# A change to a kernel

A Trainium2 kernel in raw Bass. Each change is traced through the code before it is run; then its result is given, and at the end why.

## The inputs

From the reference program:

~~~python
D_MODEL = 1024
BATCH = 1
SEQ = 512
DEPTH = 2
GRID_W = 64
CTX_LEN = 256
HA = 4
DA = 64
HB = 8
NOPE_B = 64
ROPE_B = 32
V_B = 64
Q_RANK = 256
KV_RANK = 128
HC = 8
KVC = 2
G_C = HC // KVC
DC = 64
WINDOW = 128
BRANCH_W = 512
N_BRANCH = 3
Q_BLOCK = 128
D_FF = 2816
CONV_W = 3
ROPE_BASE = 10000.0
EPS = 1e-6
NEG_INF = -1e30
N_MOD = 6
MLA_SCALE = (NOPE_B + ROPE_B) ** -0.5
IN_WIDTHS = (HA * 2 * DA, HA * 2 * DA, HA * 2 * DA, Q_RANK, KV_RANK, ROPE_B, HC * DC, KVC * DC, KVC * DC)
IN_SPLITS = tuple(int(v) for v in np.cumsum(IN_WIDTHS)[:-1])
N_IN = int(sum(IN_WIDTHS))
MIX_WIDTH = D_MODEL
SSD_HEADS = 8
SSD_HEAD_DIM = 64
SSD_INNER = SSD_HEADS * SSD_HEAD_DIM
SSD_GROUPS = 2
SSD_STATE = 128
SSD_CONV = 4
SSD_CHUNK = 256
SSD_XBC = SSD_INNER + 2 * SSD_GROUPS * SSD_STATE
SC_HEADS = 4
SC_HEAD_DIM = 64
SC_WIDTH = SC_HEADS * SC_HEAD_DIM
SC_CONV = 3
NSA_HEADS = 4
NSA_HEAD_DIM = 64
NSA_WIDTH = NSA_HEADS * NSA_HEAD_DIM
NSA_KV = NSA_HEAD_DIM
CMP_BLOCK = 32
NEG = -1e30
def setup_inputs(seed=0):
    out = dict(first_inputs(seed))
    for name, value in second_inputs(seed + 1).items():
        if name != "x":
            out[name + "_2"] = value
    return out
def setup_inputs(seed=0):
    import zlib
    import numpy as np
    out = dict(_drawn_inputs(seed))
    spreads = {}
    factors = {'g_norm1': 8.0,
     'lam': 5.02,
     'g_diff': 8.0,
     'g_cq': 8.0,
     'g_ckv': 8.0,
     'sink': 8.0,
     'b_gate': 8.0,
     'g_norm2': 3.742,
     'conv_b': 3.916,
     'ssd_d_2': 5.028,
     'ssd_norm_w_2': 3.178,
     'cmp_k_pos_2': 64.0,
     'cmp_v_pos_2': 29.553,
     'ffn_norm_w_2': 3.112,
     'ffn_conv_b_2': 3.179,
     'final_norm_w_2': 8.738,
     'cmp_k_w1_2': 3.162,
     'cmp_k_w2_2': 3.18}
    for name, (base, spread) in spreads.items():
        noise = np.random.default_rng([zlib.crc32(name.encode()), seed]).standard_normal(out[name].shape)
        drawn = base * np.exp(spread * noise) if base else spread * noise
        out[name] = jnp.asarray(drawn.astype(out[name].dtype))
    for name, factor in factors.items():
        out[name] = (out[name] * factor).astype(out[name].dtype)
    return out
~~~

## The kernel

This version passes the check below. Parts that the changes do not touch are left out, as marked.

~~~python
from contextlib import ExitStack, nullcontext
import numpy as np
import concourse.bass as bass
from concourse import mybir
F32 = mybir.dt.float32
F32R = mybir.dt.float32r
ALU = mybir.AluOpType
ACT = mybir.ActivationFunctionType
AX = mybir.AxisListType
P = 128
D = 1024
KT = D // P
LAT, CTX = 512, 256
T = CTX + LAT
LATC, CTXC = (CTX, T), (0, CTX)
# ... lines 16 to 27 left out
        self.sem, self.base = sem, 0
# ... lines 29 to 32 left out
def column(v):
    return np.ascontiguousarray(np.asarray(v).reshape(-1, P).T)
# ... lines 35 to 48 left out
class Core:
    def __init__(self, nc, ctx, inp, out, sources, small_at, tables_at):
# ... lines 51 to 55 left out
        self.stream = with_ctx.sbuf("residual_stream", P, KT, T)
        self.ring = with_ctx.sbuf("weight_ring", P, RING, SLOT)
        self.probs = with_ctx.sbuf("probs", P, 4, T)
# ... lines 59 to 65 left out
        self.tables = self.turned = self.ada_ring = self.cond = self.scratch = self.splits = None
        self.ada_sources = []
        self.psum = ctx.enter_context(nc.psum_tensor("banks", [P, 8, BANK], F32))
# ... lines 69 to 94 left out
        self.max_ready = signal("max_ready")
        self.exp_ready = signal("exp_ready")
        self.probs_ready = signal("probs_ready")
        self.probs_turned = signal("probs_turned")
        self.turned_copied = signal("turned_copied")
        self.output_ready = signal("output_ready")
        self.output_stored = signal("output_stored")
# ... lines 102 to 135 left out
        at, width = self.tables_at[name]
        return self.tables[:, at:at + width]
    def vec(self, name):
        at, width = self.small_at[name]
# ... lines 140 to 153 left out
    def ends(self, **raised):
        for name, n in raised.items():
            self.signals[name].stage_ends(n)
def prepare(k):
    nc = k.nc
    lams = k.probs[:, 1, 0:DEPTH * 4 * 64].rearrange("p (a b c) -> p a b c", a=DEPTH, b=4)
    with nc.Block() as block:
# ... lines 161 to 168 left out
        def _(dve):
# ... lines 170 to 174 left out
            for l in range(DEPTH):
                for pair in range(2):
                    dve.tensor_tensor(k.probs[:, 0, 64 * (2 * l + pair):64 * (2 * l + pair) + 64],
                                      lams[:, l, 2 * pair, :], lams[:, l, 2 * pair + 1, :],
# ... lines 179 to 181 left out
                              AX.X, ALU.add).then_inc(k.prep_vector.sem, 1)
            dve.wait_ge(*k.prep_scalar(1))
            for l in range(DEPTH):
                dve.tensor_scalar(k.scalars[:, 8 + l:9 + l], k.scalars[:, 5 + 2 * l:6 + 2 * l],
                                  k.scalars[:, 4 + 2 * l:5 + 2 * l], -LAM_INIT[l],
                                  ALU.subtract, ALU.add).then_inc(k.prep_vector.sem, 1)
                dve.tensor_scalar(k.scalars[:, 10 + l:11 + l], k.vec(f"g_diff{l}"), 1.0 - LAM_INIT[l], None,
                                  ALU.mult).then_inc(k.prep_vector.sem, 1)
                dve.tensor_scalar(k.scalars[:, 16 + 8 * l:24 + 8 * l], k.vec(f"sink{l}"), -1.0, None,
                                  ALU.mult).then_inc(k.prep_vector.sem, 1)
            dve.memset(k.scalars[:, 12:13], EPS).then_inc(k.prep_vector.sem, 1)
            dve.memset(k.head_squares[:, :], 1.0)
            dve.memset(k.mods[:, DEPTH - 1, ADA_FIRST:48, 1:2], 0.0)
        @block.scalar
        def _(act):
            act.wait_ge(*k.prep_loaded(4 * 16))
            act.activation(k.cond, k.cond, ACT.Silu)
            act.wait_ge(*k.prep_vector(5))
            act.activation(k.scalars[:, 4:8], k.scalars[:, 0:4], ACT.Exp).then_inc(k.prep_scalar.sem, 1)
    k.ends(prep_loaded=64, prep_vector=12, prep_scalar=1, taps_added=16, hidden_ready=16,
           product_stored=16, gate_product=16)
def modulation_tile(k, dve, n, ring_at, done, slots):
    l, tile = divmod(n, 48)
    dve.wait_ge(k.ada_landed[ring_at % ADA_RING], 16 * (ring_at // ADA_RING + 1))
    for s in range(modulated_streams(n)):
        if done >= slots:
            dve.wait_ge(*k.modulated(done - slots + 1))
        at = D * (done % slots)
        dve.scalar_tensor_tensor(k.scratch[:, at:at + D], k.ada_ring[:, ring_at % ADA_RING, :], 1.0, k.cond[:, s, :],
# ... lines 211 to 214 left out
def add_modulation_bias(k, dve, l, a, b, streams, done):
    dve.wait_ge(*k.modulated(done))
    bias = k.vec(f"b_ada{l}")[:, a:b].unsqueeze(2).to_broadcast([P, b - a, streams])
# ... lines 218 to 223 left out
        at = ring_at + n - first
# ... lines 225 to 228 left out
def modulated_gains(k, dve, l, which):
    at = 8 + 24 * which
    gain = k.vec(f"g_norm{which + 1}{l}").unsqueeze(2).to_broadcast([P, KT, 2])
    dve.scalar_tensor_tensor(k.gains[:, which, :, :], k.mods[:, l, at:at + 8, :], 1.0, gain,
                             ALU.add, ALU.mult).then_inc(k.gains_ready.sem, 1)
def norm(k, groups, dim, ranges, split=None, modulation=None, summed=False, ahead=0, block=None):
    nc = k.nc
    flat = [(g, i, tile) for g, group in enumerate(groups) for i, tile in enumerate(group)]
    dims = dim if isinstance(dim, list) else [dim] * len(groups)
    ranges_of = ranges if isinstance(ranges[0], list) else [ranges] * len(groups)
    before = [sum(len(ranges_of[h]) for h in range(g)) for g in range(len(groups) + 1)]
    tiles_before = [sum(len(ranges_of[h]) * len(groups[h]) for h in range(g)) for g in range(len(groups) + 1)]
    R = len(ranges_of[0])
    shifted = flat[0][2][3] is not None
    def sums(g, s):
        return SQUARES_BANK if summed else 4 * (g % 2) + s
    going_on = block is not None
    tile_ready = k.normed_ready if going_on else k.low_ready
    with nullcontext(block) if going_on else nc.Block() as block:
# ... lines 248 to 251 left out
        def _(act):
            n = 0
            for t in range(len(groups) + 1):
                for src, _, _, _ in () if summed or t == len(groups) else groups[t]:
# ... lines 256 to 264 left out
                if not summed:
                    act.wait_ge(*k.squares_summed(sum(len(group) for group in groups[:g + 1])))
                if g >= 1:
                    act.wait_ge(*k.inverse_ready(before[g]))
                for s, (a, b, _) in enumerate(ranges_of[g]):
                    act.activation(k.probs[:, 2, a:b], k.psum[:, sums(g, s), 0:b - a], ACT.Sqrt,
# ... lines 271 to 286 left out
        def _(pe):
            n = 0
            for g, group in enumerate(() if summed else groups):
                if g >= 2:
                    pe.wait_ge(*k.deviation_ready(before[g - 1]))
                for i in range(len(group)):
                    pe.wait_ge(*k.squares_ready(n + 1))
                    for s, (a, b, _) in enumerate(ranges_of[g]):
                        last = pe.matmul(k.psum[:, sums(g, s), 0:b - a], k.table("ones"),
# ... lines 296 to 299 left out
        def _(dve):
            if modulation:
                modulated_gains(k, dve, *modulation)
            for g, group in enumerate(groups):
                for s, (a, b, _) in enumerate(ranges_of[g]):
                    dve.wait_ge(*k.deviation_ready(before[g] + s + 1))
# ... lines 306 to 308 left out
                dve.wait_ge(*k.inverse_ready(before[g + 1]))
# ... lines 310 to 315 left out
            for q, (_, _, (_, dst, _, _)) in enumerate(flat if split else ()):
                dve.wait_ge(*k.high_ready(ahead + q + 1))
                high = split[0][q].bitcast(F32)
                if shifted:
                    rest = dve.scalar_tensor_tensor(split[1][q], dst, flat[q][2][3](ranges_of[0][0][2]), high,
                                                    ALU.add, ALU.subtract)
                else:
                    rest = dve.tensor_tensor(split[1][q], dst, high, ALU.subtract)
                rest.then_inc(tile_ready.sem, 1)
    squares = 0 if summed else len(flat)
    k.ends(squares_ready=squares, squares_summed=squares, deviation_ready=before[-1],
           inverse_ready=before[-1], scaled_ready=tiles_before[-1],
# ... lines 328 to 330 left out
def stream_norm(k, l, which, target, ranges, split=None, columns=(0, T), summed=False, ahead=0, block=None):
# ... lines 332 to 336 left out
def triple(stationary, moving):
    return [(stationary[0], moving[0]), (stationary[0], moving[1]), (stationary[1], moving[0])]
def split_tiles(k, block, sources, highs, lows):
# ... lines 340 to 348 left out
    def _(dve):
        for n, (source, high, low) in enumerate(zip(sources, highs, lows)):
            dve.wait_ge(*k.high_ready(n + 2))
            dve.tensor_tensor(low, source, high.bitcast(F32), ALU.subtract).then_inc(k.normed_ready.sem, 1)
    k.ends(high_ready=len(sources), normed_ready=len(sources))
def split_high(k, act, n0, panel, width, busy):
    act.wait_ge(*k.landed(n0 + panel))
    if busy is not None:
# ... lines 357 to 359 left out
def split_low(k, dve, n0, r, width, ready):
    s = (n0 + r) % RING
    dve.wait_ge(*ready)
    dve.tensor_tensor(k.splits[1][:, s, 0:width], k.ring[:, s, 0:width],
                      k.splits[0][:, s, 0:width].bitcast(F32), ALU.subtract).then_inc(k.low_ready.sem, 1)
# ... lines 365 to 374 left out
def split_parts(k, n0, r, at, width=P):
# ... lines 376 to 380 left out
def project_inputs(k, l, context, mixed, highs, lows, keys, values, latents, window_keys, window_values):
# ... lines 382 to 384 left out
    targets = ([latents[:, c, :] for c in range(4)] + [keys[:, h, :] for h in range(4)]
               + [mixed[:, h, :] for h in range(4)] + [window_keys] + [mixed[:, 8 + r, :] for r in range(4)]
# ... lines 387 to 389 left out
    scaled = lambda c: keys[:, c % 4, :]
# ... lines 391 to 401 left out
    with nc.Block() as block:
# ... lines 403 to 413 left out
        def _(pe):
# ... lines 415 to 422 left out
            def swap(q):
# ... lines 424 to 429 left out
                pe.matmul(swap_bank(q), k.table(f"swap_{table(q)}"), targets[q][:, CTX:T], start=True,
# ... lines 431 to 477 left out
        def _(pool):
            if ada:
                load_modulations(k, pool, 0, ada, 0)
            for q in ROTATED:
# ... lines 482 to 487 left out
                pool.tensor_tensor(k.probs[:, 0, 0:LAT], targets[q][:, CTX:T], k.table(f"cos_{table(q)}"),
                                   ALU.mult).then_inc(k.cosine_part.sem, 1)
        @block.scalar
        def _(act):
# ... lines 492 to 497 left out
            def square_latent(n):
# ... lines 499 to 502 left out
                act.activation(k.probs[:, 1 if n == 1 else 3, lo:T], latents[:, n, lo:T], ACT.Square).then_inc(
# ... lines 504 to 556 left out
        def _(dve):
# ... lines 558 to 566 left out
            def low_chunk(c):
                for s, (a, b) in enumerate(columns):
                    dve.wait_ge(*k.rounded_ready(2 * c + s + 1))
                    dve.scalar_tensor_tensor(lows[:, c, a:b], scaled(c)[:, a:b], k.mods[:, l, c, s:s + 1],
                                             highs[:, c, a:b].bitcast(F32), ALU.add, ALU.subtract).then_inc(
# ... lines 572 to 582 left out
            def rotate(q):
                i, rows = q - ROPE_KEY, targets[q][:, CTX:T]
# ... lines 585 to 626 left out
    k.ends(constants_loaded=16, squares_ready=KT + 3, squares_summed=KT + 2, deviation_ready=2 + latent_sums,
# ... lines 628 to 631 left out
    if ada:
        k.ends(modulated=k.rows_done, tokens_loaded=16)
def project_latents(k, l, context, mixed, keys, values, latents, rope_queries, squares):
# ... lines 635 to 638 left out
    inverse = k.head_inverse
    scratch = k.turned
    gain = k.scalars[:, 10 + l:11 + l]
    lo = 0 if context else 2
    jobs = [(0, 512 + m * P, queried, rope_queries[:, m, :]) for m in range(2)]
    jobs += [(0, m * P, queried, mixed[:, 4 + m, :]) for m in range(4)]
    jobs += [(1, m * P, columns, keys[:, m, :]) for m in range(4)]
# ... lines 646 to 649 left out
    with nc.Block() as block:
# ... lines 651 to 661 left out
        def _(pe):
# ... lines 663 to 681 left out
            def finish_head(h):
# ... lines 683 to 685 left out
                for block_ in range(lo, 6):
                    at = block_ * P
                    out = k.psum[:, 7, at:at + P] if block_ < 2 else k.psum[:, 6, at - CTX:at - CTX + P]
                    last = pe.matmul(out, mixed[:, h, at:at + P], k.probs[:, h, at:at + P], start=True, stop=True)
                last.then_inc(k.head_turned.sem, 1)
            def swap(m):
                pe.wait_ge(*k.product_stored(m + 1))
                pe.matmul(k.psum[:, 4 + m, :], k.table("swap_32"), rope_queries[:, m, CTX:T], start=True,
# ... lines 694 to 713 left out
        def _(pool):
            for m in range(2):
                pool.wait_ge(*k.product_stored(m + 1))
                pool.tensor_tensor(scratch[:, 2 * m, 0:LAT], rope_queries[:, m, CTX:T], k.table("cos_32"),
                                   ALU.mult).then_inc(k.cosine_part.sem, 1)
        @block.scalar
        def _(act):
            act.activation(inverse[:, :], squares[:, :], ACT.Sqrt, bias=k.scalars[:, 12:13],
# ... lines 722 to 732 left out
        def _(dve):
            def spread(h):
                at = 6 * h
                view = k.probs[:, h, :].rearrange("p (a b) -> p a b", b=P)
                ident = k.table("ident").unsqueeze(1).to_broadcast([P, 6, P])
                dve.tensor_tensor(view, ident, inverse[:, at:at + 6].unsqueeze(2).to_broadcast([P, 6, P]),
                                  ALU.mult).then_inc(k.diagonal_ready.sem, 1)
            def rotate(m):
                dve.wait_ge(*k.rope_swapped(m + 1))
                dve.tensor_tensor(scratch[:, 2 * m + 1, 0:LAT], k.psum[:, 4 + m, :], k.table("sin_32"),
# ... lines 743 to 745 left out
                dve.tensor_tensor(rope_queries[:, m, CTX:T], scratch[:, 2 * m, 0:LAT], scratch[:, 2 * m + 1, 0:LAT],
                                  ALU.add)
            def store_head(h):
                dve.wait_ge(*k.head_turned(h + 1))
                for s, (a, b) in enumerate(queried):
                    dve.tensor_scalar(mixed[:, h, a:b], k.psum[:, 6 + s, 0:b - a], gain, None, ALU.mult).then_inc(
                        k.head_stored.sem, 1)
            dve.wait_ge(*k.deviation_ready(1))
            dve.reciprocal(inverse[:, :], inverse[:, :]).then_inc(k.inverse_ready.sem, 1)
            dve.wait_ge(*k.inverse_ready(1))
            for h in range(4):
                spread(h)
            rotate(0)
            store_head(0)
            rotate(1)
            for h in range(1, 4):
                store_head(h)
# ... lines 763 to 769 stand in the diff
    per = 1 if combined else 2
    slots = len(turned)
    groups = [sum(step["last"] for step in steps[:t]) for t in range(U)]
    sums = k.scalars[:, 32:36]
    biases, sinks, inverses = (k.scalars[:, 36 + 4 * i:40 + 4 * i] for i in range(3))
# ... lines 775 to 802 stand in the diff
                n = per * t + j
                pe.wait_ge(*k.probs_ready(n + 1))
                if n >= 1:
                    pe.wait_ge(*k.turned_copied(n))
                for c, size in chunks(steps[t]):
                    last = pe.transpose(turning()[0:size, c * P:(c + 1) * P],
                                        k.probs[:, (2 * t + j) % 4, c * P:c * P + size], k.table("ident"))
                last.then_inc(k.probs_turned.sem, 1)
            def weigh(t):
                step = steps[t]
                pe.wait_ge(*k.turned_copied(per * (t + 1)))
                if step["first"] and groups[t] >= 2:
                    pe.wait_ge(*k.output_stored(groups[t] - 1))
                parts = chunks(step)
                for c, size in parts:
                    for j in range(per):
                        weights = turned[(per * t + j) % slots][0:size, c * P:(c + 1) * P]
                        operands = (weights, step["values"][0][c]) if combined else (step["values"][j][c], weights)
                        out = result(t) if combined else result(t)[64 * j:64 * j + 64, :]
                        last = pe.matmul(out, *operands, start=(step["first"] and c == 0),
                                         stop=(step["last"] and c == len(parts) - 1))
# ... lines 824 to 838 stand in the diff
        def _(dve):
            linked = 0
            def link(instruction):
                nonlocal linked
                linked += 1
                instruction.then_inc(k.vector_link.sem, 1)
                dve.wait_ge(*k.vector_link(linked))
            def maximum(t, j):
                m, step = 2 * t + j, steps[t]
                bias, sink = one(biases, m), step["sink"]
                dve.wait_ge(*k.scores_ready(m + 1))
                if step["mask"] is not None:
                    if t >= 2:
                        dve.wait_ge(*k.probs_turned(per * (t - 2) + min(j, per - 1) + 1))
                    dve.tensor_tensor_reduce(k.probs[:, m % 4, 0:step["keys"]], scores(m, step["keys"]),
                                             step["mask"], -1.0, 3e38 if sink is None else sink[j][1],
                                             ALU.add, ALU.min, accum_out=bias).then_inc(k.max_ready.sem, 1)
                elif sink is None:
                    dve.tensor_reduce(bias, scores(m, step["keys"]), AX.X, ALU.max, negate=True).then_inc(
                        k.max_ready.sem, 1)
                else:
                    link(dve.tensor_reduce(bias, scores(m, step["keys"]), AX.X, ALU.max, negate=True))
                    dve.tensor_tensor(bias, bias, sink[j][1], ALU.min).then_inc(k.max_ready.sem, 1)
            def normalise(t, j):
                m, step = 2 * t + j, steps[t]
                p, total, inverse = k.probs[:, m % 4, 0:step["keys"]], one(sums, m), one(inverses, m)
                dve.wait_ge(*k.exp_ready(m + 1))
                if step["sink"] is not None:
                    link(dve.tensor_tensor(total, total, one(sinks, m), ALU.add))
                if step["keep"] is not None:
                    link(dve.scalar_tensor_tensor(p, p, 1.0, step["keep"], ALU.mult, ALU.mult, accum_out=total))
# ... lines 870 to 881 stand in the diff
                else:
                    dve.tensor_scalar(p, p, inverse, None, ALU.mult).then_inc(k.probs_ready.sem, 1)
# ... lines 884 to 905 stand in the diff
            def exponential(t, j):
                m, step = 2 * t + j, steps[t]
                p, bias = k.probs[:, m % 4, 0:step["keys"]], one(biases, m)
                act.wait_ge(*k.max_ready(m + 1))
                if step["sink"] is not None:
                    act.activation(one(sinks, m), step["sink"][j][0], ACT.Exp, bias=bias)
                if step["mask"] is not None:
                    act.activation(p, p, ACT.Exp, bias=bias, scale=-1.0, accum_out=one(sums, m)).then_inc(
                        k.exp_ready.sem, 1)
                else:
                    if t >= 2:
                        act.wait_ge(*k.probs_turned(per * (t - 2) + min(j, per - 1) + 1))
                    act.activation(p, scores(m, step["keys"]), ACT.Exp, bias=bias,
                                   accum_out=one(sums, m)).then_inc(k.exp_ready.sem, 1)
            def copy(t, j):
                n, rows, width = per * t + j, min(P, steps[t]["keys"]), len(chunks(steps[t])) * P
                act.wait_ge(*k.probs_turned(n + 1))
                if n >= slots:
                    act.wait_ge(*k.output_ready((n - slots) // per + 1))
                act.activation(turned[n % slots][0:rows, 0:width], turning()[0:rows, 0:width],
                               ACT.Copy).then_inc(k.turned_copied.sem, 1)
            def square(t):
                act.wait_ge(*k.output_stored(t + 1))
                if t >= 12:
                    act.wait_ge(*k.squares_ready(t - 11))
# ... lines 931 to 949 stand in the diff
                square(t)
    k.ends(scores_ready=2 * U, max_ready=2 * U, exp_ready=2 * U, probs_ready=per * U, probs_turned=per * U,
           turned_copied=per * U, output_ready=U, output_stored=sum(step["last"] for step in steps),
           vector_link=k.linked, squares_ready=0 if scratch is None else U)
def merge(k, block, l, mixed, highs, lows, merged, context, ada):
    nc, count = k.nc, 24
    @block.scalar
    def _(act):
# ... lines 958 to 973 left out
    before = (-2, 0, 1, 3, 5, 6)
# ... lines 975 to 992 left out
    def _(pe):
        with pe.Fori(0, count // 6) as i:
            for q in range(6):
                branch = q % 3
                pe.wait_ge(*k.low_ready(i * 6 + (q + 1)))
                pe.wait_ge(*k.gate_product(i * (10 * R) + before[q] * R))
                for region, (a, b) in regions:
# ... lines 1000 to 1004 left out
                    for c in range(4):
                        last = pe.matmul(part, k.slot(n0 + q)[:, (KT + c) * P:(KT + c + 1) * P],
                                         mixed[:, 4 * branch + c, a:b], start=(c == 0), stop=(c == 3))
                    last.then_inc(k.product_ready.sem, 1)
    @block.scalar
    def _(act):
        for n in range(count):
# ... lines 1012 to 1014 left out
            for region, (a, b) in regions:
                act.wait_ge(*k.product_ready(n * R + region + 1))
                act.wait_ge(*k.gate_product(i * (10 * R) + before[q] * R))
# ... lines 1018 to 1021 left out
    def _(dve):
        modulated = tiles = 0
        def modulate_until(end):
            nonlocal modulated, tiles
            while tiles < end:
# ... lines 1027 to 1067 left out
    k.ends(product_ready=R * count, gates_ready=R * count, gate_product=R * 40, high_ready=count,
           low_ready=count, modulated=k.modulated_count, prep_loaded=16 if ada else 0,
           prep_scalar=1 if ada else 0)
def add_product(k, highs, lows, kt, halves, regions, scale, squares, block):
# ... lines 1072 to 1078 left out
    first, end = regions[0][0]
    n = end - first
# ... lines 1081 to 1139 left out
    def _(act):
        squared = 0
        def square():
# ... lines 1143 to 1146 left out
            act.activation(squared_tiles[:, squared % 2 if squared else 2, 0:n], k.stream[:, squared, first:end],
# ... lines 1148 to 1157 left out
    def _(dve):
        def body(i, final):
            for r in range(body_tiles):
# ... lines 1161 to 1165 left out
                for region, ((a, b), _, which) in enumerate(regions):
                    dve.wait_ge(*k.product_ready(i * panels_per_body + (r + 1) * halves))
                    factor = 1.0
                    if scale is not None:
# ... lines 1170 to 1177 left out
    k.ends(product_ready=count, product_stored=R * tiles, high_ready=count, low_ready=count,
           squares_ready=tiles if squares else 0, squares_added=tiles - 2 if squares else 0)
def ffn_up(k, block, highs, lows, hidden_highs, hidden_lows, n, weights, biases, causal):
# ... lines 1181 to 1187 left out
    def sums(r, half):
# ... lines 1189 to 1202 left out
    def _(pe):
        with pe.Fori(0, FF_TILES // 2) as i:
            for r in range(2):
                for half in range(2):
# ... lines 1207 to 1209 left out
                    for c in range(KT):
                        if r + half == 0:
                            pe.wait_ge(*k.normed_ready(c + 1 - KT))
                        for j, (w, x) in enumerate(triple(split_parts(k, n0, half, c * P),
                                                          (highs[:, c, :], lows[:, c, :]))):
                            last = pe.matmul(sums(r, half), w, x, start=(c + j == 0),
# ... lines 1216 to 1218 left out
    def _(act):
# ... lines 1220 to 1222 left out
        for f in range(FF_TILES):
            r = f % 2
            for half in range(2):
# ... lines 1226 to 1233 left out
                act.activation(buffer(r, half), sums(r, half), ACT.Identity, bias=biases[:, at:at + 1],
# ... lines 1235 to 1241 left out
    def _(dve):
        def low_hidden(f, r):
# ... lines 1244 to 1246 left out
            dve.tensor_tensor(low, buffer(r, 0), high.bitcast(F32), ALU.subtract).then_inc(k.roped.sem, 1)
        def tile(f, r, last):
# ... lines 1249 to 1254 left out
            for o, (tap, shift) in enumerate(others):
                if o:
                    dve.wait_ge(*k.taps_added(f * 4 + 2))
                for half in range(2):
                    s = sums(r, half)
# ... lines 1260 to 1279 left out
    k.ends(product_ready=count, high_ready=count, low_ready=count, centre_ready=2 * FF_TILES,
           taps_added=4 * FF_TILES, gated_ready=FF_TILES, hidden_ready=FF_TILES, shifted_ready=FF_TILES,
           roped=FF_TILES)
def feed_forward(k, columns, stream, normalise, conv, scale, causal, squares):
    a, b = columns
    n = b - a
    with ExitStack() as ctx:
# ... lines 1287 to 1289 left out
        with k.nc.Block() as block:
            with ExitStack() as inner:
                target = Scope(k, inner).sbuf("normed", P, KT, n)
                normalise(target, [highs[:, c, :] for c in range(KT)], [lows[:, c, :] for c in range(KT)], block)
# ... lines 1294 to 1300 left out
def step(maps, keys, values, out, mask=None, keep=None, sink=None, gate=None, subtract=None, first=True,
         last=True, square=None):
    return dict(maps=maps, keys=keys, values=values, out=out, mask=mask, keep=keep, sink=sink, gate=gate,
                subtract=subtract, first=first, last=last, square=square)
def segments(query, keys, a, b, begins=True, ends=True):
    return [(at - a, min(at + BANK, b) - a, query, keys[:, at:min(at + BANK, b)], begins, ends)
            for at in range(a, b, BANK)]
def first_model_layer(k, l):
    context = l < DEPTH - 1
    ada = 2 * 48 - ADA_FIRST if l == 0 else 0
    with ExitStack() as outer:
        scope = Scope(k, outer)
        mixed = scope.sbuf("mixed", P, 12, T)
        highs, lows = (scope.sbuf(f"normed_{part}", P, KT, T, dtype=F32R) for part in ("high", "low"))
        with ExitStack() as inner:
            mix_branches(k, l, Scope(k, inner), mixed, highs, lows, context)
        with ExitStack() as inner:
            scope = Scope(k, inner)
            merged = scope.sbuf("merged", P, KT, T)
            take_split_ring(k, scope, KT * P)
            if ada:
                k.ada_ring = scope.sbuf("modulation_ring", P, ADA_RING, D)
                k.cond = scope.sbuf("condition", P, 2, D)[:, :, :]
                k.scratch = scope.sbuf("modulation_scratch", P, D)[:, :]
            a, b = (0, T) if context else LATC
            with k.nc.Block() as block:
                merge(k, block, l, mixed, highs, lows, merged, context, ada)
# ... lines 1328 to 1338 left out
def mix_branches(k, l, scope, mixed, highs, lows, context):
    window_keys = scope.sbuf("window_keys", P, T)
    window_values = scope.sbuf("window_values", P, 6, P)
    keys = scope.sbuf("keys", P, 4, T)
    values = scope.sbuf("values", P, 6, 512)
    latents = scope.sbuf("latents", P, 4, T)
    k.tables = scope.sbuf("tables", P, k.inp["tables"].shape[1])
    squares = k.head_squares
    if l == 0:
        k.ada_ring = latents.rearrange("p a b -> p (a b)").rearrange("p (a b) -> p a b", b=D)
        k.cond = values.rearrange("p a b -> p (a b)")[:, 0:2 * D].rearrange("p (a b) -> p a b", a=2)
        k.scratch = keys.rearrange("p a b -> p (a b)")
        prepare(k)
    with ExitStack() as ctx:
        take_split_ring(k, Scope(k, ctx), KT * P)
        project_inputs(k, l, context, mixed, highs, lows, keys, values, latents, window_keys[:, :], window_values)
    rope_queries = scope.sbuf("rope_queries", P, 2, T)
    k.turned = scope.sbuf("probs_turned", P, 4, T)
    turned = [k.turned[:, s, :] for s in range(4)]
    q_tiles = [(CTX + P * i, T) for i in range(4)] + ([(P * i, CTX) for i in range(2)] if context else [])
    halves = [slice(64 * j, 64 * j + 64) for j in range(2)]
    steps = []
    for h in range(4):
        for at, end in q_tiles:
            maps = [segments(mixed[rows, h, at:at + P], keys[rows, h, :], 0, end) for rows in halves]
# ... lines 1364 to 1370 stand in the diff
        for at, end in q_tiles:
            maps = []
            for j, rows in enumerate(halves):
                turn = slice(64 * j + 32 * (pair % 2), 64 * j + 32 * (pair % 2) + 32)
                maps.append(segments(mixed[rows, 4 + pair, at:at + P], keys[rows, pair, :], 0, end, ends=False)
                            + segments(rope_queries[turn, pair // 2, at:at + P], latents[turn, 3, :], 0, end,
                                       begins=False))
# ... lines 1378 to 1384 stand in the diff
        for n in range(4):
            at = CTX + P * n
            tokens = ([1 + n] if n > 0 else []) + [0, 1, 2 + n] + ([3 + n] if n < 3 else [])
            width = P * len(tokens)
            mask = wide[:, 0 if n > 0 else P:5 * P if n < 3 else 4 * P]
            maps = []
            for rows in halves:
                query = mixed[rows, 8 + r, at:at + P]
# ... lines 1393 to 1396 left out
                    for part in ((BANK - place, size - BANK + place) if place < BANK < place + size else (size,)):
                        parts.append((place, place + part, query, window_keys[rows, source:source + part], True, True))
                        place, source = place + part, source + part
                maps.append(parts)
            steps.append(step(maps, width, [[window_values[:, t, rows] for t in tokens] for rows in halves],
                              mixed[:, 8 + r, at:at + P], mask=mask, sink=sink))
        for n in range(2 if context else 0):
            at = P * n
# ... lines 1405 to 1411 stand in the diff
WITH_HEADS = 5 + CONVOLVED
LAST_JOB = WITH_HEADS + 11
def second_branches(k, l, tile, highs, lows, normalise):
    nc = k.nc
    mixed = tile[:, 0:8, :]
    b_tiles, c_tiles, x, z, xdt, cb = (tile[:, a:b, :] for a, b in ((8, 10), (10, 12), (12, 16), (16, 20), (20, 24),
                                                                   (24, 32)))
    step_rows, total = tile[:, 32, :], tile[0:8, 33, :]
# ... lines 1420 to 1423 left out
    both, q, ks, kw = tile[:, 35, :], tile[:, 36:38, :], tile[:, 38, :], tile[:, 39, :]
    values = tile[:, 33, :].rearrange("p (a b) -> p a b", b=P)
    gathered = xdt.rearrange("p a b -> p (a b)").rearrange("p (a b) -> p a b", b=32)
    short = [mixed[:, 6, :], mixed[:, 7, :], tile[:, 8, :], tile[:, 9, :], tile[:, 10, :], tile[:, 11, :]]
    places = [None, 12, 13, 14, 15, 8, 9, 10, 11, 16, 17, 18, 19]
    targets = [tile[:, place, :] if place else None for place in places]
    targets += short + [both, q[:, 0, :], q[:, 1, :], ks, kw, mixed[:, 7, :]]
# ... lines 1431 to 1433 left out
    rope_scratch = k.turned[:, :, :].rearrange("p a b -> p (a b)").rearrange("p (a b) -> p a b", b=LAT)
# ... lines 1435 to 1441 left out
    def turned(r):
# ... lines 1443 to 1447 left out
    with nc.Block() as block:
        normalise(block)
# ... lines 1450 to 1462 left out
        def _(pe):
# ... lines 1464 to 1507 left out
            def weigh_head(h):
                rows = slice(64 * (h % 2), 64 * (h % 2) + 64)
                if h >= 4 and h % 2 == 0:
                    pe.wait_ge(*k.output_stored(h - 3))
# ... lines 1512 to 1517 left out
            def swap(r):
                pe.wait_ge(*turned(r))
# ... lines 1520 to 1542 left out
            def turn_values():
                pe.wait_ge(*stored(LAST_JOB))
                for t in range(4):
                    last = pe.transpose(k.psum[:, 4, t * P:(t + 1) * P], mixed[:, 7, t * P:(t + 1) * P],
# ... lines 1547 to 1582 left out
        def _(act):
# ... lines 1584 to 1653 left out
            for c in range(4):
                act.wait_ge(*k.output_stored(2 * c + 2))
                act.activation(k.probs[:, c, 0:LAT], mixed[:, c, :], ACT.Square).then_inc(k.squares_ready.sem, 1)
# ... lines 1657 to 1669 left out
        def _(pool):
# ... lines 1671 to 1682 left out
            for r, (source, rows) in enumerate(turns):
                pool.wait_ge(*turned(r))
# ... lines 1685 to 1689 left out
        def _(dve):
            linked = 0
            def link(instruction):
                nonlocal linked
                linked += 1
                instruction.then_inc(k.vector_link.sem, 1)
                dve.wait_ge(*k.vector_link(linked))
# ... lines 1697 to 1708 left out
            def finish_pair(m):
                dve.wait_ge(*k.output_ready(8 * (m + 1)))
                dve.scalar_tensor_tensor(mixed[:, m, :], x[:, m, :], k.vec(f"ssd_d{l}")[:, m:m + 1], pair_bank(m),
                                         ALU.mult, ALU.add).then_inc(k.output_stored.sem, 1)
                dve.wait_ge(*k.output_stored(2 * m + 1))
                dve.tensor_tensor(mixed[:, m, :], mixed[:, m, :], z[:, m, :], ALU.mult).then_inc(
                    k.output_stored.sem, 1)
            def convolve(m):
                weights = k.vec(f"sc_conv{l}").rearrange("p (a b) -> p a b", a=3)
                u, y = short[4 + m], mixed[:, 4 + m, :]
                dve.wait_ge(*stored(WITH_HEADS + 4 + m))
                link(dve.tensor_tensor(u, short[2 + m], u, ALU.mult))
                link(dve.tensor_scalar(y, u, weights[:, 2, m:m + 1], None, ALU.mult))
                for shift in (1, 2):
                    link(dve.scalar_tensor_tensor(y[:, shift:LAT], u[:, 0:LAT - shift], weights[:, 2 - shift, m:m + 1],
# ... lines 1724 to 1736 left out
            def gather():
# ... lines 1738 to 1742 left out
                for part in range(2):
                    rows = slice(64 * part, 64 * part + 64)
                    for half in range(2):
                        pos = k.vec(f"cmp_pos{l}")[rows, 16 * half:16 * half + 16].unsqueeze(1).to_broadcast(
# ... lines 1747 to 1754 left out
            link(dve.tensor_scalar(r1, r0, -1.0, None, ALU.mult))
# ... lines 1756 to 1761 left out
            link(dve.tensor_scalar(r3, r1, -1.0, None, ALU.add))
            link(dve.tensor_scalar(r5, r3, 1e-30, None, ALU.max))
            link(dve.reciprocal(r5, r5))
# ... lines 1765 to 1767 left out
            link(dve.tensor_tensor(r4, r4, r5, ALU.mult))
            link(dve.tensor_tensor(r4, r4, r2, ALU.mult))
            link(dve.scalar_tensor_tensor(r3, r3, 0.0, r2, ALU.is_equal, ALU.mult))
            link(dve.tensor_tensor(r4, r4, r3, ALU.add))
            link(dve.scalar_tensor_tensor(r0, r0, 0.0, r4, ALU.max, ALU.add))
            next_low(3)
            taps(2)
            link(dve.tensor_scalar(r1, r0, k.scalars[0:8, 13:14], -1.0, ALU.mult, ALU.mult))
            link(dve.memset(r2, 1.0))
# ... lines 1777 to 1783 left out
            for t in range(4):
                dve.wait_ge(*k.swapped_ready(t + 1))
                dt = columns[:, 16 * t:16 * t + 8].unsqueeze(2).to_broadcast([P, 8, 64])
# ... lines 1787 to 1791 left out
            for h in range(HEADS):
                dve.wait_ge(*k.scores_ready(h + 1))
                for j in range(4):
# ... lines 1795 to 1797 left out
                    dve.tensor_scalar(k.probs[:, n % 4, j * P:LAT], select_bank(h)[:, j * P:LAT],
                                      columns[:, 16 * j + 8 + h:16 * j + 9 + h], 0.0, ALU.subtract,
# ... lines 1800 to 1818 left out
            for c in range(4):
                dve.scalar_tensor_tensor(mixed[:, c, :], mixed[:, c, :], k.vec(f"ssd_norm{l}")[:, c:c + 1],
# ... lines 1821 to 1823 left out
    k.ends(product_ready=jobs, product_stored=jobs - CONVOLVED, high_ready=jobs, low_ready=jobs,
# ... lines 1825 to 1827 left out
           output_stored=8, rope_swapped=5, cosine_part=5, sine_part=5, roped=5, blocks_landed=64, blocks_gathered=5,
           block_product=3, block_gated=2, squares_ready=4, squares_summed=1, deviation_ready=1, inverse_ready=1,
           vector_link=k.linked)
    steps = []
    for pair in range(2):
        halves = [slice(64 * j, 64 * j + 64) for j in range(2)]
        for n in range(4):
            query = [q[rows, pair, n * P:(n + 1) * P] for rows in halves]
            out = mixed[:, 6 + pair, n * P:(n + 1) * P]
            end = P * (n + 1)
            gate = [[gates[:, 12 * n + 3 * h + j:12 * n + 3 * h + j + 1] for h in (2 * pair, 2 * pair + 1)]
                    for j in range(3)]
            steps.append(step([[(0, 31, query[j], cmp_keys[halves[j], :], True, True)] for j in range(2)], 31, [[cmp_values]] * 2,
                              out, mask=k.table("cmp_add")[:, 31 * n:31 * n + 31],
                              keep=k.table("cmp_keep")[:, 31 * n:31 * n + 31], gate=gate[0], last=False))
            for j, keys in enumerate((ks, kw)):
# ... lines 1844 to 1850 stand in the diff
         summed=summed, ahead=ahead, block=block)
def load_constants(k, target, name):
    with k.nc.Block() as block:
        @block.sync
        def _(sp):
            sp.dma_start(target, k.inp[name]).then_inc(k.constants_loaded.sem, 16)
    k.ends(constants_loaded=16)
def second_model_layer(k, l):
    with ExitStack() as ctx:
# ... lines 1860 to 1863 left out
        k.turned = scope.sbuf("probs_turned", P, 2, T)
# ... lines 1865 to 1876 left out
def store_result(k):
    with k.nc.Block() as block:
        @block.sync
        def _(sp):
            sp.dma_start(k.out.rearrange("(c p) t -> p c t", p=P), k.stream[:, :, CTX:T]).then_inc(
                k.result_stored.sem, 16)
            sp.wait_ge(*k.result_stored(16))
def build(nc, inp, out, sources, small_at, tables_at, tables_at_2, stop=None):
    with ExitStack() as ctx:
        k = Core(nc, ctx, inp, out, sources, small_at, tables_at)
        k.rope_columns = (CTX, T)
# ... lines 1888 to 1890 left out
        plain_norm(k, k.vec("g_final"), k.stream[:, :, CTX:T])
# ... lines 1892 to 1894 left out
        plain_norm(k, k.vec("final_norm"), k.stream[:, :, CTX:T])
# ... lines 1896 to 1899 left out
        at, half = f % dim, dim // 2
# ... lines 1901 to 1905 left out
def rotation(angles, dim):
    index = np.arange(P) % (dim // 2)
    return np.cos(angles).T[index].astype(np.float32), np.sin(angles).T[index].astype(np.float32)
# ... lines 1909 to 1915 left out
    at, where = 0, {}
# ... lines 1917 to 1957 left out
def lay_out(a):
# ... lines 1959 to 1962 left out
    for l in range(DEPTH):
        arrays[f"ada_{l}"] = np.ascontiguousarray(a["w_ada"][l].T).reshape(48, P, D)
# ... lines 1965 to 1976 left out
        turned = uq[:, :, 64:].reshape(256, 2, 2, 2, 32).transpose(0, 1, 3, 2, 4)
        add(f"uq_{l}", panels(np.concatenate([uq[:, :, 0:64].reshape(256, 512), turned.reshape(256, 256)], axis=1),
# ... lines 1979 to 1993 left out
    for l in range(DEPTH):
# ... lines 1995 to 2005 left out
        small.append((f"cmp_pos{l}", np.concatenate([b["cmp_k_pos"].T, b["cmp_v_pos"].T], axis=0)))
# ... lines 2007 to 2035 left out
    arrays["tokens"] = np.ascontiguousarray(tokens.T.reshape(KT, P, T).transpose(1, 0, 2))
    return arrays, order, small_at, tables_at, tables_at_2
def kernel(**inputs):
# ... lines 2039 to 2049 left out
    return np.ascontiguousarray(got.results[0]["out_0"].T)[None]
~~~

## The check

Each version is built for the chip and then run in the instruction-level simulator with its race detector on. The run must end, and the outputs must be finite and agree with the reference within bounds. A version can fail by a data race, a semaphore race, a deadlock, NaN or inf, wrong values, a read of memory that it has not written, or a refusal by the build. The simulator fills memory that was never written with NaN and refuses most reads of bytes that still belong to an earlier tile.

## Change 1, to the kernel above

~~~diff
--- before.py
+++ after.py
@@ -763,7 +763,7 @@
     k.ends(deviation_ready=1, inverse_ready=1, product_ready=TILES + TOKENS, product_stored=TILES + TOKENS,
            diagonal_ready=4, head_turned=4, head_stored=4 * len(queried), rope_swapped=2, cosine_part=2, sine_part=2,
            constants_loaded=16)
-def attention(k, steps, turned, adjacent=False, scratch=None):
+def attention(k, steps, turned, scratch=None):
     nc = k.nc
     U = len(steps)
     combined = steps[0]["subtract"] is not None
@@ -775,28 +775,30 @@
     def one(columns, m):
         return columns[:, m % 4:m % 4 + 1]
     def scores(m, keys):
-        return k.psum[:, 2 * (m % 2):2 * (m % 2) + 2, :].rearrange("p a b -> p (a b)")[:, 0:keys]
+        at = (0, 2, 6)[m % 3]
+        return k.psum[:, at:at + 2, :].rearrange("p a b -> p (a b)")[:, 0:keys]
     def turning():
         return k.psum[:, 4:6, :].rearrange("p a b -> p (a b)")
     def chunks(step):
         return [(c, min(P, step["keys"] - c * P)) for c in range((step["keys"] + P - 1) // P)]
     def result(t):
-        return k.psum[:, 6 + groups[t] % 2, 0:P]
+        at = 2 * P + groups[t] % 2 * P
+        return k.psum[:, 5, at:at + P]
     def scores_free(m):
-        before = steps[m // 2 - 1]
-        return (k.max_ready if before["mask"] is not None else k.exp_ready)(m - 1)
+        before = steps[(m - 3) // 2]
+        return (k.max_ready if before["mask"] is not None else k.exp_ready)(m - 2)
     with nc.Block() as block:
         @block.tensor
         def _(pe):
-            def score(t, maps):
-                for j in maps:
-                    if t >= 1:
+            def score(t):
+                for j in range(2):
+                    if 2 * t + j >= 3:
                         pe.wait_ge(*scores_free(2 * t + j))
                 parts = len(steps[t]["maps"][0])
                 for i in range(parts):
-                    for j in maps:
+                    for j in range(2):
                         a, b, stationary, moving, begins, ends = steps[t]["maps"][j][i]
-                        last = pe.matmul(scores(j, T)[:, a:b], stationary, moving, start=begins, stop=ends)
+                        last = pe.matmul(scores(2 * t + j, T)[:, a:b], stationary, moving, start=begins, stop=ends)
                         if i == parts - 1:
                             last.then_inc(k.scores_ready.sem, 1)
             def turn(t, j):
@@ -824,15 +826,11 @@
                 last.then_inc(k.output_ready.sem, 1)
             for t in range(U + 2):
                 if t < U:
-                    score(t, (0, 1) if adjacent else (0,))
-                if not adjacent and t >= 2:
-                    weigh(t - 2)
+                    score(t)
                 if 1 <= t <= U:
                     turn(t - 1, 0)
-                if adjacent and t >= 2:
+                if t >= 2:
                     weigh(t - 2)
-                if not adjacent and t < U:
-                    score(t, (1,))
                 if 1 <= t <= U and per == 2:
                     turn(t - 1, 1)
         @block.vector
@@ -870,12 +868,13 @@
                     link(dve.tensor_scalar(total, total, 1e-20, None, ALU.max))
                 link(dve.reciprocal(inverse, total))
                 if combined and j == 1:
-                    link(dve.tensor_tensor(inverse, inverse, step["subtract"], ALU.mult))
+                    link(dve.scalar_tensor_tensor(inverse, inverse, one(sums, m - 1), step["subtract"], ALU.mult,
+                                                  ALU.mult))
                     first = k.probs[:, (m - 1) % 4, 0:step["keys"]]
                     dve.scalar_tensor_tensor(first, p, inverse, first, ALU.mult, ALU.add).then_inc(
                         k.probs_ready.sem, 1)
                 elif combined:
-                    link(dve.tensor_scalar(p, p, inverse, None, ALU.mult))
+                    pass
                 elif step["gate"] is not None:
                     dve.tensor_scalar(p, p, inverse, step["gate"][j], ALU.mult, ALU.mult).then_inc(
                         k.probs_ready.sem, 1)
@@ -884,22 +883,20 @@
             def store(t):
                 if steps[t]["last"]:
                     dve.wait_ge(*k.output_ready(t + 1))
-                    dve.tensor_copy(steps[t]["out"], result(t)).then_inc(k.output_stored.sem, 1)
+                    if combined:
+                        copied = dve.tensor_scalar(steps[t]["out"], result(t), one(inverses, 2 * t), None, ALU.mult)
+                    else:
+                        copied = dve.tensor_copy(steps[t]["out"], result(t))
+                    copied.then_inc(k.output_stored.sem, 1)
             for t in range(U + 2):
                 if 1 <= t <= U:
                     normalise(t - 1, 0)
-                    if adjacent:
-                        normalise(t - 1, 1)
+                    normalise(t - 1, 1)
                 if t < U:
                     maximum(t, 0)
-                    if adjacent:
-                        maximum(t, 1)
-                if 1 <= t <= U and not adjacent:
-                    normalise(t - 1, 1)
+                    maximum(t, 1)
                 if t >= 2:
                     store(t - 2)
-                if t < U and not adjacent:
-                    maximum(t, 1)
             k.linked = linked
         @block.scalar
         def _(act):
@@ -931,19 +928,13 @@
                 act.activation(scratch[:, t % 12, :], steps[t]["out"], ACT.Square,
                                accum_out=steps[t]["square"]).then_inc(k.squares_ready.sem, 1)
             for t in range(U + 1):
-                if adjacent and 1 <= t:
+                if t >= 1:
                     copy(t - 1, 0)
                 if t < U:
                     exponential(t, 0)
-                    if adjacent:
-                        exponential(t, 1)
-                if not adjacent and t >= 1:
-                    copy(t - 1, 0)
+                    exponential(t, 1)
                 if t >= 1 and per == 2:
                     copy(t - 1, 1)
-                if t < U:
-                    if not adjacent:
-                        exponential(t, 1)
                 if scratch is not None and t >= 3:
                     square(t - 3)
             for t in range(U - 2, U) if scratch is not None else ():
@@ -1364,7 +1355,7 @@
             steps.append(step(maps, end, [[values[:, c, P * h:P * h + P] for c in range(end // P)]],
                               mixed[:, h, at:at + P], subtract=k.scalars[:, 8 + l:9 + l],
                               square=squares[:, 6 * h + at // P:6 * h + at // P + 1]))
-    attention(k, steps, turned, adjacent=True, scratch=rope_queries.rearrange("p a b -> p (a b)").rearrange("p (a b) -> p a b", b=P))
+    attention(k, steps, turned, scratch=rope_queries.rearrange("p a b -> p (a b)").rearrange("p (a b) -> p a b", b=P))
     project_latents(k, l, context, mixed, keys, values, latents, rope_queries, squares)
     steps = []
     for pair in range(4):
@@ -1378,7 +1369,7 @@
             steps.append(step(maps, end, [[values[:, c, 128 * pair + 64 * j:128 * pair + 64 * j + 64]
                                            for c in range(end // P)] for j in range(2)],
                               mixed[:, 4 + pair, at:at + P]))
-    attention(k, steps, turned, adjacent=True)
+    attention(k, steps, turned)
     steps, wide = [], k.tables[:, 0:5 * P]
     for r in range(4):
         sink = [(k.vec(f"sink{l}")[:, h:h + 1], k.scalars[:, 16 + 8 * l + h:17 + 8 * l + h]) for h in (r, 4 + r)]
@@ -1405,7 +1396,7 @@
             maps = [segments(mixed[rows, 8 + r, at:at + P], window_keys[rows, :], 0, CTX) for rows in halves]
             steps.append(step(maps, CTX, [[window_values[:, t, rows] for t in range(2)] for rows in halves],
                               mixed[:, 8 + r, at:at + P], sink=sink))
-    attention(k, steps, turned, adjacent=True)
+    attention(k, steps, turned)
 CONVOLVED = 8
 GATED = range(1 + CONVOLVED, 5 + CONVOLVED)
 HEADS = 8
@@ -1844,7 +1835,7 @@
                 steps.append(step([segments(query[i], keys[halves[i], :], 0, end) for i in range(2)], end,
                                   [[values[:, c, 64 * j:64 * j + 64] for c in range(n + 1)]] * 2, out,
                                   mask=k.table("wide")[:, BANK - end:BANK], gate=gate[1 + j], first=False, last=(j == 1)))
-    attention(k, steps, [tile[:, 24 + s, :] for s in range(4)], adjacent=True)
+    attention(k, steps, [tile[:, 24 + s, :] for s in range(4)])
 def plain_norm(k, gain, target, split=None, summed=True, ahead=0, block=None):
     norm(k, [[(k.stream[:, c, CTX:T], target[:, c, :], lambda s, c=c: gain[:, c:c + 1], None)
               for c in range(KT)]], D, [(0, LAT, 0)], split,
~~~

### Trace

1. Hunks in order.
 - `attention` loses `adjacent`. Every printed caller drops `adjacent=True`.
 - `scores` moves from banks 0-1 and 2-3 by `m % 2` to banks 0-1, 2-3 and 6-7 by `m % 3`.
 - `result` moves from column 0 of banks 6 and 7 to bank 5, columns 256-383 or 384-511.
 - `scores_free(m)` now waits for count `m - 2`, on the signal chosen by `steps[(m - 3) // 2]`. `score` applies it from m = 3.
 - The PE, DVE and ACT loops keep only the former adjacent order.
 - `normalise` for `combined` leaves the j = 0 map unscaled and multiplies inverse 1 by sum 0.
 - `store` for `combined` multiplies by inverse 0.

2. Signatures. The printed calls pass `k, steps, turned` and optionally `scratch`, so they fit. `score(t)` takes both maps in each trip.

3. Score slots. The bank pair of m was last held by m - 3.
 - m = 3 waits for count 1, meaning map 0. m = 4 (t = 2, j = 0) waits for count 2, meaning map 1. m = 47 waits for count 45, meaning map 44. Every count is exact.
 - Masked steps are released by `max_ready`, because `tensor_tensor_reduce` puts the masked scores in `k.probs` and exp then reads `p`. Unmasked steps are released by `exp_ready`, because exp reads the PSUM scores last. `(m - 3) // 2` selects the step that owns map m - 3.
 - The widest map has 768 columns: one whole bank and 256 columns of the next. Banks 6 and 7 no longer hold results.

4. Could the loops deadlock? Middle trip t.
 - PE `score(t)` needs exp of map 2t - 2. ACT issues that in trip t - 1, after `copy(t-2, 0)`. The copy needs `turn(t-2, 0)`, which PE issues in trip t - 1 after `score(t-1)`, itself ahead of `score(t)`.
 - `weigh(t-2)` needs `turned_copied(per*(t-1))`. The last such copy is in ACT trip t - 1, behind `exponential(t-1, ·)`, whose scores and maxima come from trip t - 1.
 - `turn(t-1, 1)` waits for `copy(t-1, 0)`, which is first in ACT trip t. It needs only `turn(t-1, 0)` and, for slot reuse, `output_ready(t-2)`, given by `weigh(t-3)` in PE trip t - 1.
 - `square(t-3)` needs `store(t-3)`, from DVE trip t - 1. No cycle appears.

5. Is the deferred scaling right? The old result was p0/s0 + c·p1/s1, with c = `subtract`. The new buffer holds p0 + p1·(c·s0/s1), and `store` multiplies by 1/s0, which gives the same value.
 - `one(sums, m - 1)` is 2t mod 4. It is overwritten by exp of map 2t + 4, which waits for a maximum that DVE issues after `normalise(t+1, ·)`.
 - The reciprocal for j = 0 passes through `link`, so DVE has waited for its completion before the store. Inverse 2(t-2) mod 4 is rewritten by `normalise(t, 0)` in DVE trip t + 1, after `store(t-2)` in trip t.
 - Both scalars are [P, 1] SBUF columns of one dtype, and the store has one PSUM input. The operands are legal for the Vector engine, and the values hold.

6. Does `result` overlap `turning()` in bytes? `turning()` is `k.psum[:, 4:6, :]`. With 768 keys the chunks c = 4 and 5 land in bank 5, columns 0-255. `result` starts at `2 * P` = 256. Elements are disjoint, but the bank and the partitions are shared.

7. Could transposes clear the accumulation bits of a result? A start clears the whole 2 KiB bank in its quadrants.
 - In the first layer each group is one step, and its `weigh` issues all its matmuls with no transpose between them.
 - In the second layer a group spans three steps with turns between them, but `end` is at most 512 and the other width is 31, so chunks stay at c <= 3, in bank 4. Groups do not interleave either. The sums survive.

8. Is access to bank 5 ordered between PE and ACT? Take the first `attention` call: per = 1, keys = 768, trip t = 2 on PE.
 - `turn(1, 0)` transposes six chunks and raises `probs_turned` to 2.
 - `weigh(0)` follows. Its wait is `pe.wait_ge(*k.turned_copied(per * (t + 1)))` with t = 0, so count 1. That was already required by `turn(1, 0)`, whose n = 1 waits for `turned_copied(1)`. The `output_stored` wait applies only from `groups[t] >= 2`.
 - ACT `copy(1, 0)` waits for `probs_turned(2)`, then reads `turning()[0:128, 0:768]`, bank 5 columns 0-255 included.
 - The same signal releases the copy just as PE starts `weigh(0)` into bank 5, columns 256-383. `weigh(0)` does not wait for `turned_copied(2)`, and the copy does not wait for `output_ready(1)`: n = 1 is below slots = 4. Nothing orders the two accesses.
 - The Trainium skill's PSUM page says that a TensorE write and a ScalarE read of one bank and 32-partition quadrant at once raise `PSUM_COLLISION`, even at disjoint columns. Both accesses here cover all 128 partitions.

9. Is access ordered between PE and DVE? `store(0)` waits for `output_ready(1)` and reads bank 5. PE meanwhile goes on to `score(3)`, then `turn(2, 0)`, whose chunks 4 and 5 write bank 5. That turn waits for `probs_ready(3)` and `turned_copied(2)`. DVE issues `normalise(2, 0)` in trip 3, after `store(0)` in trip 2, so this pair is held back mostly by DVE's order.
 - With per = 2 the gap is open: after `weigh(t-2)`, `turn(t-1, 1)` needs `probs_ready` from `normalise(t-1, 1)`, issued before `store(t-2)`. PE writes bank 5 while DVE reads the result there.
 - In the second layer, `weigh` of group g needs only `output_stored(g - 1)`, so group g is written while group g - 1 is read. These were different banks before and are both bank 5 now.

10. Before the change, results in banks 6 and 7 shared no bank with `turning()`, and two adjacent groups alternated banks. That separation, not a semaphore, kept `weigh(0)` and `copy(1, 0)` apart, and the move to bank 5 removes it without a new wait.

11. Weighing. Slots, counts, scaling and accumulation bits close. The unordered pair in bank 5, `weigh(0)` against `copy(1, 0)`, comes in the first attention call and is released by one signal, so it is met on nearly any schedule. The step 9 pairs follow. The remaining doubt is whether the detector judges by bank or only by bytes, since the bytes are disjoint. A PSUM bank conflict reported as a data race is forecast.

Verdict before the run: it fails with a data race (chance of passing: 13 in 100).

### Result

The version failed with a data race.

~~~text
PsumBankConflict: PSUM bank conflict (core 0): Activation READ(banks) and the earlier PE WRITE(banks) both use PSUM bank 5, partitions 0-31, and nothing orders them: the earlier instruction is PE instruction #1080 and engine Activation is only synchronized with PE instructions through #1074.
Prior Instruction I-1902 :  PE Matmult out=[dt.float32@banks_set+2816:[[4096, 128], [1, 128]]] in=[dt.float32@values_3_set+2560:[[3072, 128], [1, 128]], dt.float32@probs_turned_3_set+640:[[3072, 128], [1, 128]]] start_tensor_calc=False stop_tensor_calc=True tile_size=(128, 128) tile_position=(0, 0)  update:S[output_ready]++1
Current Instruction I-2683 : ACT Activation wait:S[probs_turned]>=2 out=[dt.float32@probs_turned_3_set+768:[[3072, 128], [1, 768]]] in=[dt.float32@banks_set+2048:[[4096, 128], [1, 768]], 0, 1, 0] func=ActivationFunctionType.Copy  update:S[turned_copied]++1
~~~

## Trying a fix

Step 8 found this. PE #1080 is the last matmul of `weigh(0)` (`banks` + 2816, bank 5 column 256); ACT, synchronized only through #1074, is `copy(1, 0)`. `weigh` must await every copy already released; step 9's turn and group pairs need ordering too.

~~~diff
--- before.py
+++ after.py
@@ -813,7 +813,7 @@
             def weigh(t):
                 step = steps[t]
-                pe.wait_ge(*k.turned_copied(per * (t + 1)))
-                if step["first"] and groups[t] >= 2:
-                    pe.wait_ge(*k.output_stored(groups[t] - 1))
+                pe.wait_ge(*k.turned_copied(per * min(t + 2, U)))
+                if step["first"] and groups[t] >= 1:
+                    pe.wait_ge(*k.output_stored(groups[t]))
                 parts = chunks(step)
                 for c, size in parts:
@@ -829,9 +829,8 @@
                     score(t)
                 if 1 <= t <= U:
-                    turn(t - 1, 0)
+                    for j in range(per):
+                        turn(t - 1, j)
                 if t >= 2:
                     weigh(t - 2)
-                if 1 <= t <= U and per == 2:
-                    turn(t - 1, 1)
         @block.vector
         def _(dve):
~~~

Copies of both released turns finish before `weigh(t - 2)`. The next turn's `probs_ready` follows `store(t - 2)` in DVE order, so bank 5 alternates turn, copy, weigh, store. The group wait covers the last trip. `copy(t - 1, 1)` needs only `score(t)`, its turn and `weigh(t - 3)`, so no cycle appears. A second fault in the score slots or the deferred scaling could still show, but both recount cleanly; a pass is likely. Chance of passing: 86 in 100.

The patched version failed with a data race.

~~~text
RaceCondition: Single-core race (core 0)
WRITE(scalars_1) without proper synchronization with prior op READ(scalars_1) which is DVE instruction #157, but this WRITE is only synchronized with DVE instructions through #155.
Prior Instruction I-2342 : DVE TensorScalarPtr wait:S[output_ready]>=1 out=[dt.float32@mixed_2_set+256:[[9216, 128], [1, 128]]] in=[dt.float32@banks_set+2816:[[4096, 128], [1, 128]], dt.float32@scalars_1_set+44:[[64, 128], [1, 1]]] op0=AluOpType.mult reverse0=False op1=AluOpType.bypass reverse1=False apply_transpose=False is_tensor_scalar_addr=False is_scalar_tensor_tensor=False is_tensor_tensor_scan=False negate_second_output=False  update:S[output_stored]++1
Current Instruction I-2344 : DVE Reciprocal wait:S[exp_ready]>=5 out=[dt.float32@scalars_1_set+44:[[64, 128], [1, 1]]] in=[dt.float32@scalars_1_set+32:[[64, 128], [1, 1]]]  update:S[vector_link]++1
~~~

### A second try, on top of the first

The bank 5 fault no longer shows; another that it hid does. DVE #157 is `store(0)`, reading `one(inverses, 0)`, column 44 (32 + 4 + 8), as its scale. The current write is the reciprocal of map 4 in `normalise(2, 0)`, also column 44 as 4 % 4 = 0; it waits for `exp_ready` 5 and is synchronized with DVE only through #155. Trace step 5 took program order as enough, but the race check wants a completion wait between them. Change 1 set it off by making `store` read an inverse; formerly `store` was a plain copy. Before that reciprocal DVE must wait for `store(t - 2)`, which is `output_stored(t - 1)`, since each combined step stores once. Odd inverses are not read by `store`, and the linked waits of later maps cover them.

~~~diff
--- before.py
+++ after.py
@@ -866,4 +866,6 @@
                     link(dve.scalar_tensor_tensor(p, p, 1.0, step["keep"], ALU.mult, ALU.mult, accum_out=total))
                     link(dve.tensor_scalar(total, total, 1e-20, None, ALU.max))
+                if combined and j == 0 and t >= 2:
+                    dve.wait_ge(*k.output_stored(t - 1))
                 link(dve.reciprocal(inverse, total))
                 if combined and j == 1:
~~~

`store(t - 2)` is issued in DVE trip t, and `normalise(t, 0)` in trip t + 1, so the wait is for an instruction already issued and cannot deadlock. Count t - 1 matches one store per combined step. The other deferred operand, sum 0, is rewritten only after a later maximum releases the exponential. The per = 2 calls have not been reached with the new turn order, which leaves some risk; a pass is likely. Chance of passing: 84 in 100.

The patched version passed the check.

The run confirms that the patched version passes the check; it was not run on a chip. It cures both faults but adds more order than needed: `weigh` awaits every copy of the next step even where at most 512 keys leave `turning()` in bank 4, which `result` does not use. The group wait was not tested alone. The first try's "needs only" is false: `copy(t - 1, 1)` also follows `exponential(t, 1)`, whose maximum follows `normalise(t - 1, 1)`.

## Why change 1 failed

The first rule is in the message and on the Trainium skill's PSUM page: two engines in one bank and quadrant must be ordered, whatever the columns. A chip is exposed too: the page reports `PSUM_COLLISION` and wrong data for overlapping readers. Whether these two meet in time there is not run.

The second rule is the race check's: program order on DVE does not by itself order a rewrite of a scalar after an instruction that reads it. What a chip does with that pair is not run.

The trace in hindsight. Step 8 decided it. Step 4 is false for the first call: "behind `exponential(t-1, ·)`"; with per = 1 the last copy needed is `copy(t-2, 0)`, which ACT issues before `exponential(t-1, ·)`. Its no-cycle finding is unaffected.

Step 5 closed the rewrite of inverse 0 on DVE issue order alone, and the second run reported exactly that; the patched version adds the wait.

Step 9 is false for the second layer: "so group g is written while group g - 1 is read". The first `weigh` of a group follows the next step's `turn`, whose `probs_ready` DVE raises after that store. The gap exists where a group is one step and the last `weigh` has no such turn before it.

The first run settles step 11's doubt: the detector judges by bank, not only by bytes.

To carry over. When a change moves a PSUM tile into a bank partly used by another tile, check that waits order every pair of engines on that bank and quadrant, directly or through other instructions, even where the columns are disjoint. When it makes an instruction read an operand that it did not read before, find the next write of those bytes and the wait that orders it after the read, also on one engine.
